# A change to a kernel

A Trainium2 kernel in Tile. Each change is traced through the code before it is run; then its result is given, and at the end why.

## The inputs

From the reference program:

~~~python
D_MODEL = 1024
BATCH = 1
SEQ = 256
DEPTH = 2
D_MIX = D_MODEL
HEAD_DIM = 64
N_FOX_HEADS = 4
N_GMLP_GROUPS = 4
N_NSA_HEADS = 4
N_NSA_KV = 1
N_POOL_GROUPS = 4
W_FOX = N_FOX_HEADS * HEAD_DIM
W_GMLP = N_GMLP_GROUPS * HEAD_DIM
W_NSA = N_NSA_HEADS * HEAD_DIM
W_POOL = N_POOL_GROUPS * HEAD_DIM
W_NSA_KV = N_NSA_KV * HEAD_DIM
IN_SPLITS = (W_FOX, W_FOX, W_FOX, N_FOX_HEADS, W_GMLP, W_GMLP, W_NSA, W_NSA_KV, W_NSA_KV, W_NSA_KV, W_NSA_KV, W_NSA_KV, W_NSA_KV, 3 * N_NSA_HEADS, W_POOL)
N_IN = 3 * W_FOX + N_FOX_HEADS + 2 * W_GMLP + W_NSA + 6 * W_NSA_KV + 3 * N_NSA_HEADS + W_POOL
D_FF = 2816
ROPE_THETA = 500000.0
ROPE_DIM = HEAD_DIM // 4
Q_BLOCK = 128
NSA_Q_BLOCK = 64
GMLP_CHUNK = 128
CMP_LEN = 32
CMP_STRIDE = 16
CMP_HIDDEN = 256
SEL_LEN = 64
SEL_TOP = 16
WINDOW = 512
POOL_SIZES = (2, 4, 8, 16)
FFN_RES_WEIGHT = 0.5
EPS = 1e-6
NEG_INF = -1e30
SEL_FORCE = 1e3
kernel_name = 'hybrid_fox_gmlp_nsa_pool_macaron'
F32 = jnp.float32
~~~

The reference program's inputs, by name, type and shape:

~~~text
x: float32 [1, 256, 1024]
ffn1_norm: float32 [2, 1024]
ffn1_w1: float32 [2, 1024, 2816]
ffn1_w3: float32 [2, 1024, 2816]
ffn1_w2: float32 [2, 2816, 1024]
mix_norm: float32 [2, 1024]
w_in: float32 [2, 1024, 2192]
w_out: float32 [2, 1024, 1024]
fox_f_bias: float32 [2, 4]
fox_q_norm: float32 [2, 64]
fox_k_norm: float32 [2, 64]
gmlp_v_norm: float32 [2, 256]
gmlp_w_s: float32 [2, 4, 128, 128]
gmlp_b_s: float32 [2, 4, 128]
nsa_q_norm: float32 [2, 64]
nsa_kc_norm: float32 [2, 64]
nsa_ks_norm: float32 [2, 64]
nsa_kw_norm: float32 [2, 64]
nsa_cmp_pos_k: float32 [2, 32, 64]
nsa_cmp_k_w1: float32 [2, 2048, 256]
nsa_cmp_k_w2: float32 [2, 256, 64]
nsa_cmp_pos_v: float32 [2, 32, 64]
nsa_cmp_v_w1: float32 [2, 2048, 256]
nsa_cmp_v_w2: float32 [2, 256, 64]
nsa_gate_bias: float32 [2, 12]
pool_w: float32 [2, 4, 64, 64]
pool_scale: float32 [2, 256]
ffn2_norm: float32 [2, 1024]
ffn2_w1: float32 [2, 1024, 2816]
ffn2_w3: float32 [2, 1024, 2816]
ffn2_w2: float32 [2, 2816, 1024]
~~~

## The kernel

This version passes the check below.

~~~python
from types import SimpleNamespace
import numpy as np
import concourse.bass as bass
import concourse.tile as tile
from concourse import mybir
from concourse._compat import with_exitstack
F32 = mybir.dt.float32
F32R = mybir.dt.float32r
AF = mybir.ActivationFunctionType
ALU = mybir.AluOpType
AX = mybir.AxisListType
PSUM = bass.MemoryType.PSUM
L = 2
T = 256
D = 1024
DFF = 2816
NM = DFF // 128
EPS = 1e-6
NEG = -1e30
NC = 15
_COLS = {}
_o = 0
for _n, _w in (("fq", 256), ("fk", 256), ("fv", 256), ("ff", 4), ("gu", 256), ("gv", 256), ("nq", 256),
               ("kc", 64), ("vc", 64), ("ks", 64), ("vs", 64), ("kw", 64), ("vw", 64), ("ng", 12), ("pz", 256)):
    _COLS[_n] = (_o, _w)
    _o += _w
NIN = _o
_GROUPS = {"A": ("kc", "vc", "gv"), "B": ("nq", "ks", "kw"), "D": ("fv", "vs", "vw", "ff", "ng"), "C": ("fq", "fk")}
_GW = {g: sum(_COLS[n][1] for n in ns) for g, ns in _GROUPS.items()}
_KORD = (2, 3, 6, 7, 4, 5, 0, 1)
def _offsets(items):
    at, o = {}, 0
    for n, w in items:
        at[n] = (o, w)
        o += w
    return at, o
_PAR, _NPAR = _offsets((("mix_g", 8), ("ffn2_g", 8), ("fgq", 1), ("fgk", 1), ("ngain", 384),
                        ("gvn", 256), ("bs", 256), ("bias16", 16), ("pos", 32), ("pscale", 2), ("kcn", 64),
                        ("cw2", 256), ("wsT", 512), ("pw", 256)))
_CON, _NCON = _offsets((("mask", 256),
                        ("rope", 64), ("crope", 32), ("cmask", 32), ("crow", 2), ("eighth", 14),
                        ("band", 1088), ("stack", 16)))
@with_exitstack
def tile_macaron(ctx, tc, xT, g0, const0, consts, params, w13, w2, wA, wB, wD, wC, wE, wcmp, wo, out):
    nc = tc.nc
    def pool(name, bufs, **kw):
        return ctx.enter_context(tc.tile_pool(name=name, bufs=bufs, **kw))
    const = pool("const", 1)
    raws = pool("raw", 3)
    spl = pool("spl", 4)
    tp = pool("tp", 15)
    wk = pool("wk", 2)
    at = pool("at", 6)
    w1p = pool("w1p", 1)
    s2p = pool("s2p", 15)
    pa = pool("pa", 4, space=PSUM)
    ph = pool("ph", 4, space=PSUM)
    def bank_a():
        a = pa.tile([128, 512], F32)
        return a
    def bank_h():
        h = ph.tile([128, 512], F32)
        return h
    def s2():
        s = s2p.tile([128, 512], F32)
        return s
    def halves(s):
        return s.rearrange("p (a n) -> p a n", a=2)
    def split(src, n, pieces=1, between=None, cuts=4):
        h = spl.tile([128, 2048], F32R)
        lo = spl.tile([128, 2048], F32R)
        r = raws.tile([128, 2048], F32)
        for q in range(pieces):
            if between is not None:
                between(q)
            c = slice(n * q // pieces, n * (q + 1) // pieces)
            nc.sync.dma_start(r[:, c], src[:, c])
            for i in range(q * cuts // pieces, (q + 1) * cuts // pieces):
                c = slice(n * i // cuts, n * (i + 1) // cuts)
                nc.scalar.activation(h[:, c], r[:, c], AF.Copy)
                nc.vector.tensor_tensor(lo[:, c], r[:, c], h[:, c].bitcast(F32), op=ALU.subtract)
        return h[:, :n], lo[:, :n]
    def split_scaled(src, scale, n=T):
        th = tp.tile([128, n], F32R)
        tl = tp.tile([128, n], F32R)
        if scale is None:
            nc.scalar.activation(th, src, AF.Copy)
            nc.vector.tensor_tensor(tl, src, th.bitcast(F32), op=ALU.subtract)
        else:
            nc.scalar.activation(th, src, AF.Copy, scale=scale)
            nc.vector.scalar_tensor_tensor(tl, src, scale, th.bitcast(F32), op0=ALU.mult, op1=ALU.subtract)
        return th, tl
    def mm3(o, wgt, mov, start, stop):
        nc.tensor.matmul(o, wgt[0], mov[0], start=start, stop=False)
        nc.tensor.matmul(o, wgt[0], mov[1], start=False, stop=False)
        nc.tensor.matmul(o, wgt[1], mov[0], start=False, stop=stop)
    nc.scalar.preload_act_table_set("silu_and_others")
    g0t = const.tile([128, 8 * L], F32)
    nc.sync.dma_start(g0t, g0)
    x = const.tile([128, 8, T], F32)
    c0t = const.tile([128, 384], F32)
    cst = const.tile([128, _NCON], F32)
    ident, tri1 = c0t[:, 0:128], c0t[:, 128:384]
    tri, ones = tri1[:, 0:128], tri1[:, 128:256]
    def C(name, p=128):
        o, w = _CON[name]
        return cst[0:p, o:o + w]
    mhalf = const.tile([128, 16], F32)
    nc.vector.memset(mhalf, -0.5)
    mask = C("mask")
    nkz = const.tile([128, 2, 2, 256], F32)
    fkz = const.tile([128, 2, 2, 256], F32)
    kcz = const.tile([128, 2, 16], F32)
    vbd = const.tile([128, 2, 128], F32)
    pcm = const.tile([128, 8, 32], F32)
    for tl0 in (nkz, fkz, kcz, vbd, pcm):
        nc.gpsimd.memset(tl0, 0.0)
    rope = C("rope").rearrange("p (a t c) -> p a t c", a=2, t=2)
    def inv_rms(ss, n, width, p=128):
        ms = wk.tile([128, 16], F32)
        nc.gpsimd.tensor_scalar(ms[:p, :width], ss, 1.0 / n, EPS, op0=ALU.mult, op1=ALU.add)
        iv = wk.tile([128, 16], F32)
        nc.gpsimd.tensor_tensor(iv[:p, :width], ms[:p, :width], mhalf[:p, :width], op=ALU.pow)
        return iv[:p, :width]
    class Norm:
        def __init__(self, gain, on_pool=False):
            self.gain, self.xs, self.sq, self.on_pool = gain, [], [], on_pool
        def chunk(self, k):
            self.xs.append(split_scaled(x[:, k, :], self.gain[:, k:k + 1]))
            if k % 2:
                j = s2()
                xk = x[:, k - 1:k + 1, :].rearrange("p a n -> p (a n)")
                if self.on_pool:
                    nc.gpsimd.tensor_tensor(j, xk, xk, op=ALU.mult)
                else:
                    nc.scalar.activation(j, xk, AF.Square)
                self.sq.append(j)
            if k % 4 == 3:
                b, a = self.sq.pop(), self.sq.pop()
                nc.gpsimd.tensor_tensor(a, a, b, op=ALU.add)
                self.sq.append(a)
        def rstd(self):
            a, b = self.sq
            nc.gpsimd.tensor_tensor(a, a, b, op=ALU.add)
            nc.gpsimd.tensor_tensor(a[:, 0:T], a[:, 0:T], a[:, T:2 * T], op=ALU.add)
            p = bank_h()
            for t in range(2):
                nc.tensor.matmul(p[:, t:t + 1], a[:, 128 * t:128 * t + 128], ones[:, 0:1], start=True, stop=True)
            ms = wk.tile([128, 2], F32)
            nc.vector.tensor_scalar(ms, p[:, 0:2], 1.0 / D, EPS, op0=ALU.mult, op1=ALU.add)
            rs = wk.tile([128, 2], F32)
            nc.gpsimd.tensor_tensor(rs, ms, mhalf[:, 0:2], op=ALU.pow)
            return rs
    def finish(k, acc, factor, norm):
        nc.vector.scalar_tensor_tensor(x[:, k, :], acc, factor, x[:, k, :], op0=ALU.mult, op1=ALU.add)
        if norm is not None:
            norm.chunk(k)
        else:
            nc.sync.dma_start(out[:, k, :], x[:, k, :])
    def bcast_rows(rstd):
        p = bank_h()
        for t in range(2):
            nc.tensor.transpose(p[:, 128 * t:128 * t + 128], rstd[:, t:t + 1].to_broadcast([128, 128]), ident)
        rb = wk.tile([128, T], F32)
        nc.vector.tensor_copy(rb, p[:, :T])
        return rb
    def ffn(l, f, norm, gain, at_step):
        accs = [halves(bank_a()) for _ in range(4)]
        hid, w2s = {}, {}
        st = {}
        def up(m, mid=None):
            if norm is None and m == 0:
                st["norm"] = Norm(g0t, True)
                def between(q):
                    nc.sync.dma_start(x[:, 2 * q:2 * q + 2, :], xT[:, 2 * q:2 * q + 2, :])
                    for k in (2 * q, 2 * q + 1):
                        st["norm"].chunk(k)
                h, lo = split(w13[l, f, m], 2048, 4, between)
            else:
                st.setdefault("norm", norm)
                h, lo = split(w13[l, f, m], 2048, 2 if m == 1 and norm is None else 1, cuts=4 if m < 3 else 2)
            if m % 2:
                w2s[m // 2] = split(w2[l, f, m // 2], 2048, cuts=4 if m < 3 else 2)
            for fn in at_step.get(m, ()):
                fn()
            hv = h.rearrange("p (k j f) -> p k j f", k=8, j=2)
            lv = lo.rearrange("p (k j f) -> p k j f", k=8, j=2)
            p = halves(bank_h())
            st[m] = p
            for k in range(8):
                if k == 4 and mid is not None:
                    mid()
                for j in range(2):
                    mm3(p[:, j, :], (hv[:, k, j, :], lv[:, k, j, :]), st["norm"].xs[k],
                        k == 0 and j == 0, k == 7 and j == 1)
        def act(m):
            hr = halves(s2())
            nc.vector.tensor_tensor(hr, st[m], st["rb"].unsqueeze(1).to_broadcast([128, 2, T]), op=ALU.mult)
            gt = hr[:, 0, :]
            nc.scalar.activation(gt, gt, AF.Silu)
            nc.vector.tensor_tensor(gt, gt, hr[:, 1, :], op=ALU.mult)
            hid[m] = split_scaled(gt, None)
        def down(m, half):
            h, lo = w2s[m // 2]
            for c in range(4 * half, 4 * half + 4):
                s = slice(D * (m % 2) + 128 * c, D * (m % 2) + 128 * c + 128)
                mm3(accs[c // 2][:, c % 2, :], (h[:, s], lo[:, s]), hid[m],
                    m == 0 and c % 2 == 0, m == NM - 1 and c % 2 == 1)
        late = [(m, 1) for m in range(NM - 4, NM)]
        def rows():
            st["rb"] = bcast_rows(st["rstd"])
            act(0)
            act(1)
        for m in range(NM):
            up(m, rows if m == 2 else None)
            if m == 1:
                st["rstd"] = st["norm"].rstd()
            if m == 2:
                down(0, 0)
                down(0, 1)
            if m > 1:
                act(m)
                down(m - 1, 0)
                if (m - 1, 1) not in late:
                    down(m - 1, 1)
        down(*late[0])
        down(*late[1])
        down(NM - 1, 0)
        nxt = None if gain is None else Norm(gain)
        for k in range(4):
            finish(k, accs[k // 2][:, k % 2, :], 0.5, nxt)
        down(*late[2])
        down(*late[3])
        for k in range(4, 8):
            finish(k, accs[k // 2][:, k % 2, :], 0.5, nxt)
        return nxt
    def mixer(l, norm, par):
        def Pm(name, p=128):
            o, w = _PAR[name]
            return par[0:p, o:o + w]
        xs = norm.xs
        oT = {}
        e = SimpleNamespace()
        def scales():
            e.rstd = norm.rstd()
            rs8 = wk.tile([128, 2, 14], F32)
            for t in range(2):
                nc.gpsimd.tensor_scalar(rs8[:, t, :], C("eighth"), e.rstd[:, t:t + 1], None, op0=ALU.mult)
            e.rs8 = rs8
        def project(wg, n):
            ps = [bank_a(), bank_a()]
            for q in range(2):
                h, lo = split(wg[q], 4 * n)
                for kk in range(4):
                    k = 4 * q + kk
                    s = slice(n * kk, n * kk + n)
                    for t in range(2):
                        tok = slice(128 * t, 128 * t + 128)
                        mm3(ps[t][:, :n], (xs[k][0][:, tok], xs[k][1][:, tok]), (h[:, s], lo[:, s]), k == 0, k == 7)
            return ps
        def head_scales(ps, nh, width, col):
            hs = wk.tile([128, 2, 8], F32)
            for t in range(2):
                sq = s2()
                nc.scalar.activation(sq[:, :width], ps[t][:, :width], AF.Square, scale=e.rstd[:, t:t + 1])
                nc.vector.tensor_reduce(hs[:, t, :nh], sq[:, :width].rearrange("p (h d) -> p h d", d=64),
                                        op=ALU.add, axis=AX.X)
            hi = wk.tile([128, 2, 8], F32)
            nc.gpsimd.tensor_scalar(hi[:, :, :nh], hs[:, :, :nh], 1.0 / 64, EPS, op0=ALU.mult, op1=ALU.add)
            hr = wk.tile([128, 2, 8], F32, name="hrt")
            nc.gpsimd.tensor_tensor(hr[:, :, :nh], hi[:, :, :nh],
                                    mhalf.rearrange("p (a b) -> p a b", a=2)[:, :, :nh], op=ALU.pow)
            ht = wk.tile([128, 2, 8], F32)
            nc.gpsimd.tensor_tensor(ht[:, :, :nh], hr[:, :, :nh], e.rs8[:, :, col:col + nh], op=ALU.mult)
            return ht
        def head_norm(ps, ht, nh, width):
            nt = [s2(), s2()]
            for t in range(2):
                nc.vector.tensor_tensor(nt[t][:, :width].rearrange("p (h d) -> p h d", d=64),
                                        ps[t][:, :width].rearrange("p (h d) -> p h d", d=64),
                                        ht[:, t, :nh].unsqueeze(2).to_broadcast([128, nh, 64]), op=ALU.mult)
            return nt
        def transposed(blocks):
            p = bank_h()
            for i, b in enumerate(blocks):
                nc.tensor.transpose(p[:, 128 * i:128 * i + 128], b, ident)
            return halves(p)
        def a_proj():
            e.pA = project(wA[l], 384)
        def a_evac():
            kcv = w1p.tile([128, 2, 192], F32)
            gv = halves(s2())
            for t in range(2):
                nc.scalar.activation(kcv[:, t, 0:128], e.pA[t][:, 0:128], AF.Copy, scale=e.rstd[:, t:t + 1])
                nc.vector.tensor_scalar(kcv[:, t, 128:192], e.pA[t][:, 0:64], e.rstd[:, t:t + 1], None, op0=ALU.mult)
                nc.scalar.activation(gv[:, t, :], e.pA[t][:, 128:384], AF.Gelu_apprx_tanh, scale=e.rstd[:, t:t + 1])
            e.kcv, e.gv = kcv, gv
        def cmp_windows():
            pk = transposed([e.kcv[:, t, 64 * a:64 * a + 128] for a in range(2) for t in range(2)])
            blk = halves(s2())[:, :, 0:16 * NC].rearrange("p a (s n) -> p a s n", n=NC)
            pos = Pm("pos").rearrange("p (a s) -> p a s", a=2)
            bhl = w1p.tile([128, 2, 16, 2 * NC], F32R)
            for a in range(2):
                for par2 in range(2):
                    rows = slice(64 * par2, 64 * par2 + 64)
                    src = pk[rows, a ^ par2, :].rearrange("p (n l) -> p l n", l=16)[:, par2::2, :]
                    for half in range(2):
                        pp = slice(8 * half, 8 * half + 8)
                        nc.vector.tensor_tensor(blk[rows, a, pp, :], src[:, :, half:half + NC],
                                                pos[rows, a, pp].unsqueeze(2).to_broadcast([64, 8, NC]), op=ALU.add)
                nc.scalar.activation(bhl[:, a, :, 0:NC], blk[:, a], AF.Copy)
                nc.vector.tensor_tensor(bhl[:, a, :, NC:2 * NC], blk[:, a], bhl[:, a, :, 0:NC].bitcast(F32),
                                        op=ALU.subtract)
            e.bhl = bhl
        def cmp_hidden(a):
            p = bank_h()
            for q in range(2):
                h, lo = split(wcmp[l, a, q], 2048)
                for s in range(8):
                    cs = slice(256 * s, 256 * s + 256)
                    nc.tensor.matmul(p[0:2 * NC, 0:256], e.bhl[:, a, 8 * q + s, :], h[:, cs],
                                     start=q == 0 and s == 0, stop=False)
                    nc.tensor.matmul(p[0:NC, 0:256], e.bhl[:, a, 8 * q + s, 0:NC], lo[:, cs],
                                     start=False, stop=q == 1 and s == 7)
            hid = wk.tile([32, 256], F32)
            nc.vector.tensor_copy(hid[0:2 * NC, :], p[0:2 * NC, 0:256])
            return hid
        def cmp_gelu(a, hid):
            p = bank_h().rearrange("p (h n) -> p h n", h=2)
            for hb in range(2):
                nc.tensor.matmul(p[:, hb, 0:NC], hid[0:2 * NC, 128 * hb:128 * hb + 128], C("stack", 2 * NC)[:, 0:NC],
                                 start=True, stop=True)
            if a == 0:
                ch = w1p.tile([128, 2, 16], F32)
                nc.scalar.activation(ch[:, :, 0:NC], p[:, :, 0:NC], AF.Gelu_apprx_tanh)
                e.ch = ch
            else:
                chv = w1p.tile([128, 2, 4, 32], F32)
                nc.gpsimd.memset(chv, 0.0)
                for hb in range(2):
                    e.gelu = nc.scalar.activation(chv[:, hb, :, 0:NC], p[:, hb, 0:NC].unsqueeze(1).to_broadcast([128, 4, NC]),
                                         AF.Gelu_apprx_tanh)
                e.chv = chv
        def cmp_out():
            cw2 = Pm("cw2").rearrange("p (a h d) -> p a h d", a=2, h=2)
            pv = bank_h()
            for hb in range(2):
                nc.tensor.matmul(pv[:, 0:64], e.chv[:, hb].rearrange("p g n -> p (g n)"), cw2[:, 1, hb, :],
                                 start=hb == 0, stop=hb == 1)
            for g in range(4):
                rows = slice(32 * g, 32 * g + 32)
                nc.vector.tensor_copy(vbd[rows, g // 2, 64 * (g % 2):64 * (g % 2) + 64], pv[rows, 0:64])
            pkc = bank_h()
            for hb in range(2):
                nc.tensor.matmul(pkc[0:NC, 0:64], e.ch[:, hb, 0:NC], cw2[:, 0, hb, :], start=hb == 0, stop=hb == 1)
            kss = wk.tile([128, 1], F32)
            kcn = w1p.tile([16, 128], F32)
            nc.scalar.activation(kcn[0:NC, 64:128], pkc[0:NC, 0:64], AF.Square, accum_out=kss[0:NC, :])
            kiv = inv_rms(kss[0:NC, :], 64, 1, NC)
            nc.vector.scalar_tensor_tensor(kcn[0:NC, 0:64], pkc[0:NC, 0:64], kiv, Pm("kcn", NC), op0=ALU.mult,
                                           op1=ALU.mult)
            cr = C("crope", NC).rearrange("p (a c) -> p a c", a=2)
            ct = w1p.tile([16, 32], F32)
            nc.vector.tensor_tensor(ct[0:NC, 0:16], kcn[0:NC, 0:16], cr[:, 0, :], op=ALU.mult)
            nc.vector.tensor_tensor(ct[0:NC, 16:24], kcn[0:NC, 8:16], cr[:, 1, 0:8], op=ALU.mult)
            nc.vector.tensor_tensor(ct[0:NC, 24:32], kcn[0:NC, 0:8], cr[:, 1, 8:16], op=ALU.mult)
            nc.vector.tensor_tensor(kcn[0:NC, 0:16], ct[0:NC, 0:16], ct[0:NC, 16:32], op=ALU.add)
            nc.vector.tensor_copy(kcn[0:NC, 64:128], kcn[0:NC, 0:64])
            e.kcn = kcn
        def cmp_keys():
            p = bank_h()
            nc.tensor.transpose(p[:, 0:NC], e.kcn[0:NC, :], ident[0:NC, 0:NC])
            for par2 in range(2):
                rows = slice(64 * par2, 64 * par2 + 64)
                nc.vector.tensor_copy(kcz[rows, par2, 0:NC], p[rows, 0:NC])
        def u_proj():
            h, lo = split(wE[l, 0], 2048)
            pu = halves(bank_h())
            for c in range(2):
                for k in range(8):
                    s = slice(256 * k + 128 * c, 256 * k + 128 * c + 128)
                    mm3(pu[:, c, :], (h[:, s], lo[:, s]), xs[k], k == 0, k == 7)
            e.pu = pu
        def u_evac():
            rb = bcast_rows(e.rstd)
            uT = halves(s2())
            nc.vector.tensor_tensor(uT, e.pu, rb.unsqueeze(1).to_broadcast([128, 2, 256]), op=ALU.mult)
            nc.scalar.activation(uT, uT, AF.Gelu_apprx_tanh)
            e.uT = uT
        def gate_norm():
            gsq = halves(s2())
            nc.scalar.activation(gsq, e.gv, AF.Square)
            gss = wk.tile([128, 8], F32)
            nc.vector.tensor_reduce(gss, gsq.rearrange("p t (g d) -> p (t g) d", d=64), op=ALU.add, axis=AX.X)
            giv = inv_rms(gss, 64, 8)
            gvn = halves(s2())
            nc.vector.tensor_tensor(gvn.rearrange("p t (g d) -> p (t g) d", d=64),
                                    e.gv.rearrange("p t (g d) -> p (t g) d", d=64),
                                    giv.unsqueeze(2).to_broadcast([128, 8, 64]), op=ALU.mult)
            nc.vector.tensor_tensor(gvn, gvn, Pm("gvn").unsqueeze(1).to_broadcast([128, 2, 256]), op=ALU.mult)
            wsT = s2().rearrange("p (g t) -> p g t", g=4)
            nc.vector.tensor_tensor(wsT, Pm("wsT").rearrange("p (g t) -> p g t", g=4),
                                    tri.unsqueeze(1).to_broadcast([128, 4, 128]), op=ALU.mult)
            e.gvn, e.wsT = gvn, wsT
        def gate_mix():
            pg = halves(bank_h())
            for g in range(4):
                rows = slice(64 * (g % 2), 64 * (g % 2) + 64)
                for t in range(2):
                    nc.tensor.matmul(pg[rows, g // 2, 128 * t:128 * t + 128], e.gvn[:, t, 64 * g:64 * g + 64],
                                     e.wsT[:, g, :], start=True, stop=True)
            go = halves(s2())
            bs = Pm("bs").rearrange("p (c n) -> p c n", c=2)
            for c in range(2):
                nc.vector.tensor_tensor(go[:, c, :].rearrange("p (t n) -> p t n", t=2),
                                        pg[:, c, :].rearrange("p (t n) -> p t n", t=2),
                                        bs[:, c, :].unsqueeze(1).to_broadcast([128, 2, 128]), op=ALU.add)
            nc.vector.tensor_tensor(go, go, e.uT, op=ALU.mult)
            for c in range(2):
                oT[2 + c] = split_scaled(go[:, c, :], None)
        def z_proj():
            h, lo = split(wE[l, 1], 2048)
            pz = halves(bank_h())
            for t in range(2):
                tok = slice(128 * t, 128 * t + 128)
                for k in range(8):
                    s = slice(256 * k, 256 * k + 256)
                    mm3(pz[:, t, :], (xs[k][0][:, tok], xs[k][1][:, tok]), (h[:, s], lo[:, s]), k == 0, k == 7)
            z = halves(s2())
            for t in range(2):
                nc.scalar.activation(z[:, t, :], pz[:, t, :], AF.Copy, scale=e.rstd[:, t:t + 1])
            e.z = z
        def pool_mix():
            band = C("band").rearrange("p (g n) -> p g n", g=4)
            pp = halves(bank_h())
            for g in range(4):
                o = pp[64 * (g % 2):64 * (g % 2) + 64, g // 2, :]
                zg = slice(64 * g, 64 * g + 64)
                nc.tensor.matmul(o[:, 0:128], e.z[:, 0, zg], band[:, g, 0:128], start=True, stop=False)
                nc.tensor.matmul(o[:, 128:256], e.z[:, 1, zg], band[:, g, 128:256], start=False, stop=False)
                nc.tensor.matmul(o[:, 128:144], e.z[:, 0, zg], band[:, g, 256:272], start=False, stop=True)
            po = halves(s2())
            nc.scalar.activation(po, pp, AF.Copy)
            e.po = po
        def pool_out():
            pw = Pm("pw").rearrange("p (c e) -> p c e", c=2)
            py = halves(bank_h())
            for c in range(2):
                nc.tensor.matmul(py[:, c, :], pw[:, c, :], e.po[:, c, :], start=True, stop=True)
            for c in range(2):
                oT[6 + c] = split_scaled(py[:, c, :], Pm("pscale")[:, c:c + 1])
        def b_proj():
            e.pB = project(wB[l], 384)
        def b_stats():
            e.hB = head_scales(e.pB, 6, 384, 8)
        def b_post():
            nt = head_norm(e.pB, e.hB, 6, 384)
            nqk = w1p.tile([128, 2, 448], F32)
            nq = nqk[:, :, 0:384].rearrange("p t (h d) -> p t h d", d=64)
            for t in range(2):
                nc.vector.tensor_tensor(nqk[:, t, 0:384], nt[t][:, 0:384], Pm("ngain"), op=ALU.mult)
            ra = w1p.tile([128, 2, 6, 16], F32)
            rc = w1p.tile([128, 2, 6, 16], F32)
            def tab(i, c0, c1):
                return rope[:, i, :, c0:c1].unsqueeze(2).to_broadcast([128, 2, 6, c1 - c0])
            nc.vector.tensor_tensor(ra, nq[:, :, :, 0:16], tab(0, 0, 16), op=ALU.mult)
            nc.vector.tensor_tensor(rc[:, :, :, 0:8], nq[:, :, :, 8:16], tab(1, 0, 8), op=ALU.mult)
            nc.vector.tensor_tensor(rc[:, :, :, 8:16], nq[:, :, :, 0:8], tab(1, 8, 16), op=ALU.mult)
            nc.vector.tensor_tensor(nq[:, :, :, 0:16], ra, rc, op=ALU.add)
            nc.vector.tensor_copy(nqk[:, :, 384:448], nqk[:, :, 256:320])
            e.nqk = nqk
        def keys(dst, p, scale):
            for par2 in range(2):
                rows = slice(64 * par2, 64 * par2 + 64)
                nc.scalar.activation(dst[rows, :, par2, :], p[rows], AF.Copy,
                                     scale=1.0 if scale is None else scale[rows])
        def b_heads():
            nqT = halves(s2())
            p = transposed([e.nqk[:, t, 128 * i:128 * i + 128] for i in range(2) for t in range(2)])
            nc.scalar.activation(nqT, p, AF.Copy)
            p = transposed([e.nqk[:, t, 256 + 64 * i:384 + 64 * i] for i in range(2) for t in range(2)])
            keys(nkz, p, None)
            e.nqT = nqT
        def d_proj():
            e.pD = project(wD[l], 400)
        def d_post():
            v = w1p.tile([128, 2, 384], F32)
            gl = w1p.tile([128, 2, 16], F32)
            for t in range(2):
                nc.vector.scalar_tensor_tensor(gl[:, t, :], e.pD[t][:, 384:400], e.rstd[:, t:t + 1], Pm("bias16"),
                                               op0=ALU.mult, op1=ALU.add)
                nc.scalar.activation(v[:, t, :], e.pD[t][:, 0:384], AF.Copy, scale=e.rstd[:, t:t + 1])
            e.v, e.gl = v, gl
        def gates():
            gate = w1p.tile([128, 2, 12], F32)
            with tc.issue_after(e.gelu.ins):
                tables = nc.scalar.preload_act_table_set("natural_log_exp_and_others")
            with tc.issue_after(tables.ins):
                nc.scalar.activation(gate, e.gl[:, :, 4:16], AF.Exp, scale=-1.0)
            nc.vector.tensor_scalar(gate, gate, 1.0, None, op0=ALU.add)
            nc.vector.reciprocal(gate, gate)
            zf = e.gl[:, :, 0:4]
            lf = w1p.tile([128, 2, 4], F32)
            nc.vector.scalar_tensor_tensor(lf, zf, -1.0, zf, op0=ALU.mult, op1=ALU.min)
            nc.scalar.activation(lf, lf, AF.Exp)
            nc.scalar.activation(lf, lf, AF.Ln, bias=1.0)
            nc.vector.scalar_tensor_tensor(lf, zf, 0.0, lf, op0=ALU.min, op1=ALU.subtract)
            e.lf, e.g4 = lf, gate.rearrange("p t (h b) -> p t h b", b=3)
        def forget_sums():
            pc = bank_h()
            nc.tensor.matmul(pc[:, 0:4], tri, e.lf[:, 0, :], start=True, stop=True)
            nc.tensor.matmul(pc[:, 4:8], ones, e.lf[:, 0, :], start=True, stop=False)
            nc.tensor.matmul(pc[:, 4:8], tri, e.lf[:, 1, :], start=False, stop=True)
            cc = wk.tile([128, 2, 4], F32)
            nc.vector.tensor_copy(cc.rearrange("p t h -> p (t h)"), pc[:, 0:8])
            ncc = wk.tile([128, 2, 4], F32)
            nc.vector.tensor_scalar(ncc.rearrange("p t h -> p (t h)"), pc[:, 0:8], -1.0, None, op0=ALU.mult)
            e.cc, e.ncc = cc, ncc
        def fox_bias(hh):
            b = s2()
            p = bank_h()
            for t in range(2):
                nc.tensor.transpose(p[:, 128 * t:128 * t + 128], e.ncc[:, t, hh:hh + 1].to_broadcast([128, 128]), ident)
            nc.vector.scalar_tensor_tensor(b[:, 0:128], p[:, 0:128], e.cc[:, 0, hh:hh + 1], mask[:, 128:256],
                                           op0=ALU.add, op1=ALU.add)
            nc.vector.scalar_tensor_tensor(b[:, 128:384], p[:, 0:256], e.cc[:, 1, hh:hh + 1], mask,
                                           op0=ALU.add, op1=ALU.add)
            return b[:, 0:128], b[:, 128:384]
        def c_proj():
            e.pC = project(wC[l], 512)
        def c_stats():
            e.hC = head_scales(e.pC, 8, 512, 0)
        def c_post():
            e.fqk = head_norm(e.pC, e.hC, 8, 512)
        def c_heads():
            fqT = halves(s2())
            p = transposed([e.fqk[t][:, 128 * i:128 * i + 128] for i in range(2) for t in range(2)])
            nc.scalar.activation(fqT, p, AF.Copy, scale=Pm("fgq"))
            p = transposed([e.fqk[t][:, 256 + 128 * i:384 + 128 * i] for i in range(2) for t in range(2)])
            keys(fkz, p, Pm("fgk"))
            e.fqT = fqT
        def cmp_scores():
            p = bank_h()
            for t in range(2):
                for pair in range(2):
                    o = 32 * (2 * t + pair)
                    nc.tensor.matmul(p[:, o:o + 32].rearrange("p (a n) -> p a n", a=2)[:, :, 0:NC],
                                     e.nqT[:, pair, 128 * t:128 * t + 128], kcz[:, :, 0:NC], start=True, stop=True)
            sc = w1p.tile([128, 2, 4, 16], F32)
            nc.vector.tensor_tensor(sc[:, :, :, 0:NC],
                                    p[:, 0:128].rearrange("p (t h n) -> p t h n", t=2, h=4)[:, :, :, 0:NC],
                                    C("cmask").rearrange("p (t n) -> p t n", t=2)[:, :, 0:NC].unsqueeze(2)
                                    .to_broadcast([128, 2, 4, NC]), op=ALU.add)
            sc8 = sc.rearrange("p t h n -> p (t h) n")[:, :, 0:NC]
            cmx = wk.tile([128, 8], F32)
            nc.vector.tensor_reduce(cmx, sc8, op=ALU.max, axis=AX.X)
            nc.vector.tensor_tensor(sc8, sc8, cmx.unsqueeze(2).to_broadcast([128, 8, NC]), op=ALU.subtract)
            nc.scalar.activation(sc8, sc8, AF.Exp)
            csm = wk.tile([128, 8], F32)
            nc.vector.tensor_reduce(csm, sc8, op=ALU.add, axis=AX.X)
            crv = wk.tile([128, 2, 4], F32)
            nc.vector.reciprocal(crv.rearrange("p t h -> p (t h)"), csm)
            nc.vector.tensor_tensor(crv, crv, e.g4[:, :, :, 0], op=ALU.mult)
            nc.vector.tensor_tensor(crv, crv, C("crow").unsqueeze(2).to_broadcast([128, 2, 4]), op=ALU.mult)
            nc.vector.tensor_tensor(pcm[:, :, 0:NC], sc8,
                                    crv.rearrange("p t h -> p (t h)").unsqueeze(2).to_broadcast([128, 8, NC]),
                                    op=ALU.mult)
        def cmp_weights():
            p = bank_h()
            for t in range(2):
                nc.tensor.transpose(p[:, 128 * t:128 * t + 128],
                                    pcm[:, 4 * t:4 * t + 4, :].rearrange("p h n -> p (h n)"), ident)
            pcT = w1p.tile([128, 256], F32)
            nc.scalar.activation(pcT, p[:, 0:256], AF.Copy)
            e.pcT = pcT
        def scores(jb):
            s = bank_h()
            nc.tensor.matmul(s[:, 0:128], jb.q()[:, 0:128], jb.k[:, 0:128], start=True, stop=True)
            nc.tensor.matmul(s[:, 128:384], jb.q()[:, 128:256], jb.k[:, 0:256], start=True, stop=True)
            bias = jb.bias()
            sn = s2()
            nm = at.tile([128, 2], F32)
            sm = at.tile([128, 2], F32)
            for t, c in enumerate((slice(0, 128), slice(128, 384))):
                nc.vector.tensor_tensor_reduce(out=sn[:, c], in0=s[:, c], in1=bias[t], op0=ALU.add, op1=ALU.min,
                                               scale=-1.0, scalar=3e38, accum_out=nm[:, t:t + 1])
                nc.scalar.activation(sn[:, c], sn[:, c], AF.Exp, scale=-1.0, bias=nm[:, t:t + 1],
                                     accum_out=sm[:, t:t + 1])
            jb.s, jb.sm = sn, sm
        def weights(jb):
            rv = at.tile([128, 2], F32)
            nc.vector.reciprocal(rv, jb.sm)
            if jb.branch is not None:
                nc.vector.tensor_tensor(rv, rv, e.g4[:, :, jb.hh, jb.branch], op=ALU.mult)
            for t, c in enumerate((slice(0, 128), slice(128, 384))):
                nc.vector.tensor_scalar(jb.s[:, c], jb.s[:, c], rv[:, t:t + 1], None, op0=ALU.mult)
            p = bank_h()
            for i in range(3):
                nc.tensor.transpose(p[:, 128 * i:128 * i + 128], jb.s[:, 128 * i:128 * i + 128], ident)
            pT = s2()
            nc.scalar.activation(pT[:, 0:384], p[:, 0:384], AF.Copy)
            jb.pT = pT
        def values(jb):
            if jb.first:
                e.acc = bank_a()
            rows = slice(64 * (jb.hh % 2), 64 * (jb.hh % 2) + 64)
            nc.tensor.matmul(e.acc[rows, 0:256], e.v[:, 0, jb.v:jb.v + 64], jb.pT[:, 0:256], start=jb.branch != 2,
                             stop=False)
            nc.tensor.matmul(e.acc[rows, 128:256], e.v[:, 1, jb.v:jb.v + 64], jb.pT[:, 256:384], start=False,
                             stop=jb.branch is None)
            if jb.done is not None and jb.branch is not None:
                nc.tensor.matmul(e.acc[:, 0:256], vbd[:, jb.hh // 2, :], e.pcT, start=False, stop=True)
            if jb.done is not None:
                oT[jb.done] = split_scaled(e.acc[:, 0:256], None)
        jobs = []
        for hh in range(4):
            for br in (1, 2):
                jobs.append(SimpleNamespace(
                    hh=hh, branch=br, q=lambda hh=hh: e.nqT[:, hh // 2, :], k=nkz[:, (br - 1) ^ (hh % 2), hh % 2, :],
                    bias=lambda: (mask[:, 128:256], mask), v=192 + 64 * br, first=hh % 2 == 0 and br == 1,
                    done=4 + hh // 2 if hh % 2 and br == 2 else None))
        for hh in range(4):
            jobs.append(SimpleNamespace(
                hh=hh, branch=None, q=lambda hh=hh: e.fqT[:, hh // 2, :], k=fkz[:, hh // 2, hh % 2, :],
                bias=lambda hh=hh: fox_bias(hh), v=64 * hh, first=hh % 2 == 0, done=hh // 2 if hh % 2 else None))
        def attention(i):
            if i < len(jobs):
                scores(jobs[i])
            if 0 <= i - 2 < len(jobs):
                weights(jobs[i - 2])
            if 0 <= i - 4 < len(jobs):
                values(jobs[i - 4])
        a_proj()
        u_proj()
        scales()
        a_evac()
        z_proj()
        cmp_windows()
        u_evac()
        gate_norm()
        b_proj()
        hk = cmp_hidden(0)
        b_stats()
        gate_mix()
        hv = cmp_hidden(1)
        cmp_gelu(0, hk)
        b_post()
        pool_mix()
        cmp_gelu(1, hv)
        d_proj()
        pool_out()
        cmp_out()
        d_post()
        b_heads()
        gates()
        for i in range(2):
            attention(i)
        c_proj()
        cmp_keys()
        forget_sums()
        c_stats()
        for i in range(2, 4):
            attention(i)
        cmp_scores()
        for i in range(4, 5):
            attention(i)
        c_post()
        cmp_weights()
        for i in range(5, 7):
            attention(i)
        c_heads()
        for i in range(7, len(jobs) + 4):
            attention(i)
        nxt = Norm(Pm("ffn2_g"))
        for d in range(2):
            accs = [halves(bank_a()), halves(bank_a())]
            for q in range(2):
                h, lo = split(wo[l, d, q], 2048)
                for c in range(4):
                    for kk in range(4):
                        s = slice(512 * kk + 128 * c, 512 * kk + 128 * c + 128)
                        mm3(accs[c // 2][:, c % 2, :], (h[:, s], lo[:, s]), oT[_KORD[4 * q + kk]],
                            q == 0 and kk == 0 and c % 2 == 0, q == 1 and kk == 3 and c % 2 == 1)
            for c in range(4):
                finish(4 * d + c, accs[c // 2][:, c % 2, :], 1.0, nxt)
        return nxt
    norm = None
    for l in range(L):
        par = const.tile([128, _NPAR], F32, name="par")
        steps = {2: [lambda: nc.sync.dma_start(par, params[l])]}
        if l == 0:
            steps[1] = [lambda: nc.sync.dma_start(c0t, const0)]
            steps[3] = [lambda: nc.sync.dma_start(cst, consts)]
        o, w = _PAR["mix_g"]
        norm = ffn(l, 0, norm, par[:, o:o + w], steps)
        norm = mixer(l, norm, par)
        norm = ffn(l, 1, norm, None if l == L - 1 else g0t[:, 8 * l + 8:8 * l + 16], {})
def _constants():
    f = np.float32
    s, t = np.arange(128)[:, None], np.arange(128)[None, :]
    c = {}
    c["mask"] = np.concatenate([np.zeros((128, 128)), np.where(t <= s, 0.0, NEG)], 1)
    first = np.concatenate([np.eye(128), s <= t, np.ones((128, 128))], 1).astype(f)
    inv = f(500000.0) ** (-np.arange(8, dtype=f) * f(2.0) / f(16))
    def tables(pos):
        ang = (pos.astype(f)[:, None] * inv[None, :]).astype(np.float64)
        return np.concatenate([np.cos(ang)] * 2, 1), np.concatenate([-np.sin(ang), np.sin(ang)], 1)
    co, si = tables(np.arange(T))
    c["rope"] = np.stack([co.reshape(2, 128, 16), si.reshape(2, 128, 16)]).transpose(2, 0, 1, 3).reshape(128, 64)
    end = np.arange(NC) * 16 + 31
    co, si = tables(end)
    c["crope"] = np.zeros((128, 32))
    c["crope"][:NC] = np.concatenate([co, si], 1)
    tok = (np.arange(2)[None, :] * 128 + np.arange(128)[:, None])
    cm = np.where(end[None, None, :] <= tok[:, :, None], 0.0, NEG)
    c["cmask"] = np.concatenate([cm, np.zeros((128, 2, 1))], 2).reshape(128, 32)
    c["crow"] = (tok >= 31).astype(f)
    c["eighth"] = np.tile(np.array([0.125] * 4 + [1.0] * 4 + [0.125] * 4 + [1.0] * 2), (128, 1))
    band = np.zeros((128, 4, 272))
    for g, win in enumerate((2, 4, 8, 16)):
        ss, tt = np.arange(T)[:, None], np.arange(T)[None, :]
        m = ((ss <= tt) & (ss > tt - win)) / np.minimum(tt + 1, win) - (ss == tt)
        band[:, g, 0:128] = m[0:128, 0:128]
        band[:, g, 128:256] = m[128:256, 128:256]
        band[:, g, 256:272] = m[0:128, 128:144]
    c["band"] = band.reshape(128, 1088)
    c["stack"] = np.zeros((128, 16))
    c["stack"][0:NC, 0:NC] = c["stack"][NC:2 * NC, 0:NC] = np.eye(NC)
    return first, np.concatenate([np.asarray(c[n], dtype=f).reshape(128, w) for n, (_, w) in _CON.items()], 1)
def _pack(a):
    f = np.float32
    a = {k: np.asarray(v) for k, v in a.items()}
    col = lambda g: g.reshape(L, -1, 128).transpose(0, 2, 1)
    rep = lambda g: np.broadcast_to(g[:, None, :], (L, 128, g.shape[-1]))
    p = {}
    p["mix_g"], p["ffn2_g"] = col(a["mix_norm"]), col(a["ffn2_norm"])
    p["fgq"] = np.tile(a["fox_q_norm"], (1, 2))[:, :, None]
    p["fgk"] = np.tile(a["fox_k_norm"], (1, 2))[:, :, None]
    p["ngain"] = rep(np.concatenate([np.tile(a["nsa_q_norm"], (1, 4)), a["nsa_ks_norm"], a["nsa_kw_norm"]], 1))
    p["gvn"] = rep(a["gmlp_v_norm"])
    p["bs"] = np.repeat(a["gmlp_b_s"].reshape(L, 2, 2, 128), 64, axis=2).transpose(0, 2, 1, 3)
    p["bias16"] = rep(np.concatenate([a["fox_f_bias"], a["nsa_gate_bias"]], 1))
    pos = np.stack([a["nsa_cmp_pos_k"], a["nsa_cmp_pos_v"]], 1)
    p["pos"] = pos.reshape(L, 2, 16, 2, 64).transpose(0, 3, 4, 1, 2)
    p["pscale"] = col(a["pool_scale"])
    p["kcn"] = rep(a["nsa_kc_norm"])
    cw2 = np.stack([a["nsa_cmp_k_w2"], a["nsa_cmp_v_w2"]], 1)
    p["cw2"] = cw2.reshape(L, 2, 2, 128, 64).transpose(0, 3, 1, 2, 4)
    p["wsT"] = a["gmlp_w_s"].transpose(0, 3, 1, 2)
    pw = np.zeros((L, 2, 64, 2, 2, 64), f)
    for e in range(2):
        pw[:, e, :, :, e, :] = a["pool_w"][:, e::2].transpose(0, 2, 1, 3)
    p["pw"] = pw
    params = np.concatenate([np.asarray(p[n], dtype=f).reshape(L, 128, w) for n, (_, w) in _PAR.items()], 2)
    rows = lambda w: w.reshape(L, 8, 128, -1).transpose(0, 2, 1, 3)
    w13, w2 = [], []
    for i in (1, 2):
        up = np.stack([a[f"ffn{i}_w1"], a[f"ffn{i}_w3"]], 1).reshape(L, 2, 8, 128, NM, 128)
        w13.append(up.transpose(0, 4, 3, 2, 1, 5).reshape(L, NM, 128, 2048))
        w2.append(a[f"ffn{i}_w2"].reshape(L, NM // 2, 2, 128, D).transpose(0, 1, 3, 2, 4).reshape(L, NM // 2, 128, 2048))
    win = {n: a["w_in"][:, :, o:o + w] for n, (o, w) in _COLS.items()}
    def group(names):
        w = rows(np.concatenate([win[n] for n in names], 2))
        return w.reshape(L, 128, 2, -1).transpose(0, 2, 1, 3)
    cw1 = np.stack([a["nsa_cmp_k_w1"], a["nsa_cmp_v_w1"]], 1).reshape(L, 2, 2, 8, 128, 256)
    wo = a["w_out"].reshape(L, 8, 128, 2, 512)[:, list(_KORD)].reshape(L, 2, 4, 128, 2, 512)
    x = a["x"][0]
    const0, consts = _constants()
    return {
        "xT": x.T.reshape(8, 128, T).transpose(1, 0, 2),
        "g0": a["ffn1_norm"].reshape(L, 8, 128).transpose(2, 0, 1).reshape(128, 16),
        "const0": const0,
        "consts": consts,
        "params": params,
        "w13": np.stack(w13, 1), "w2": np.stack(w2, 1),
        "wA": group(_GROUPS["A"]), "wB": group(_GROUPS["B"]), "wD": group(_GROUPS["D"]), "wC": group(_GROUPS["C"]),
        "wE": np.stack([rows(win["gu"]).reshape(L, 128, 2048), rows(win["pz"]).reshape(L, 128, 2048)], 1),
        "wcmp": cw1.transpose(0, 1, 2, 4, 3, 5).reshape(L, 2, 2, 128, 2048),
        "wo": wo.transpose(0, 4, 1, 3, 2, 5).reshape(L, 2, 2, 128, 2048),
    }
def kernel(**inputs):
    import concourse.bacc as bacc
    from concourse.bass_utils import run_bass_kernel_spmd
    nc = bacc.Bacc("TRN2", target_bir_lowering=False, num_devices=1)
    arrays, args = {}, []
    for name, a in _pack(inputs).items():
        a = np.ascontiguousarray(a)
        arrays[f"in_{name}_dram"] = a
        args.append(nc.dram_tensor(f"in_{name}_dram", a.shape, mybir.dt.from_np(a.dtype), kind="ExternalInput").ap())
    args.append(nc.dram_tensor("out_0_dram", (128, 8, T), F32, kind="ExternalOutput").ap())
    with tile.TileContext(nc) as tc:
        tile_macaron(tc, *args)
    r = run_bass_kernel_spmd(nc, [arrays], core_ids=[0])
    return np.ascontiguousarray(r.results[0]["out_0_dram"].transpose(2, 1, 0).reshape(1, T, D))
~~~

## The check

Each version is built for the chip and then run in the instruction-level simulator with its race detector on. The run must end, and the outputs must be finite and agree with the reference within bounds. A version can fail by a data race, a semaphore race, a deadlock, NaN or inf, wrong values, a read of memory that it has not written, or a refusal by the build. The simulator fills memory that was never written with NaN and refuses most reads of bytes that still belong to an earlier tile. Tile gives a tile its slot at its first write; tiles of one tag take their slots in the order in which the code first writes them, while other ready work may be reordered; a deadlock over slots is found when the kernel is built. The race detector takes semaphore waits and drains, with what follows from them, as order. Queue order serves between TensorE's matmuls and transposes, except in the row-tile case below; on another engine it does not order a compute instruction's write after an earlier compute instruction's read, whatever the distance. It also counts as data races, when nothing orders them, two engines on one PSUM bank and 32-partition quadrant, reads included; two matmuls from different row tiles of one tiling mode into one bank and quadrant; and two Pool instructions in which different Q7 cores both read or both write the same 16 partitions, the cores being counted from each operand's start partition. A wait on an engine's compute instruction covers its earlier compute instructions. Most reads of SBUF or PSUM bytes last written under another tensor's name are refused, padding included.

## Change 1, to the kernel above

~~~diff
--- before.py
+++ after.py
@@ -66,20 +66,20 @@
         return s
     def halves(s):
         return s.rearrange("p (a n) -> p a n", a=2)
-    def split(src, n, pieces=1, between=None, cuts=4):
+    def split(src, n, cuts=4, load=True):
         h = spl.tile([128, 2048], F32R)
         lo = spl.tile([128, 2048], F32R)
         r = raws.tile([128, 2048], F32)
-        for q in range(pieces):
-            if between is not None:
-                between(q)
-            c = slice(n * q // pieces, n * (q + 1) // pieces)
-            nc.sync.dma_start(r[:, c], src[:, c])
-            for i in range(q * cuts // pieces, (q + 1) * cuts // pieces):
-                c = slice(n * i // cuts, n * (i + 1) // cuts)
+        def part(a, b):
+            nc.sync.dma_start(r[:, a:b], src[:, a:b])
+            for i in range(a, b, n // cuts):
+                c = slice(i, min(i + n // cuts, b))
                 nc.scalar.activation(h[:, c], r[:, c], AF.Copy)
                 nc.vector.tensor_tensor(lo[:, c], r[:, c], h[:, c].bitcast(F32), op=ALU.subtract)
-        return h[:, :n], lo[:, :n]
+        if load:
+            part(0, n)
+            return h[:, :n], lo[:, :n]
+        return h[:, :n], lo[:, :n], part
     def split_scaled(src, scale, n=T):
         th = tp.tile([128, n], F32R)
         tl = tp.tile([128, n], F32R)
@@ -95,8 +95,12 @@
         nc.tensor.matmul(o, wgt[0], mov[1], start=False, stop=False)
         nc.tensor.matmul(o, wgt[1], mov[0], start=False, stop=stop)
     nc.scalar.preload_act_table_set("silu_and_others")
+    idle = const.tile([128, 256], F32)
+    nc.vector.memset(idle, 0.0)
+    hot = bank_h()
+    for _ in range(5):
+        nc.tensor.matmul(hot[:, :256], idle[:, :128], idle, start=True, stop=True)
     g0t = const.tile([128, 8 * L], F32)
-    nc.sync.dma_start(g0t, g0)
     x = const.tile([128, 8, T], F32)
     c0t = const.tile([128, 384], F32)
     cst = const.tile([128, _NCON], F32)
@@ -166,33 +170,49 @@
         return rb
     def ffn(l, f, norm, gain, at_step):
         accs = [halves(bank_a()) for _ in range(4)]
-        hid, w2s = {}, {}
+        first = norm is None
+        if first:
+            norm = Norm(g0t, True)
+        w13s, hid, w2s = {}, {}, {}
         st = {}
+        def w2_slot(i):
+            w2s[i] = split(w2[l, f, i], 2048, cuts=4 if i < 1 else 2)
+        def up_products(m, k):
+            h, lo = w13s[m]
+            for j in range(2):
+                c = slice(256 * k + 128 * j, 256 * k + 128 * j + 128)
+                mm3(st[m][:, j, :], (h[:, c], lo[:, c]), norm.xs[k], k == 0 and j == 0, k == 7 and j == 1)
+        def up_first():
+            parts = []
+            for m in range(2):
+                st[m] = halves(bank_h())
+                h, lo, part = split(w13[l, f, m], 2048, load=False)
+                w13s[m] = h, lo
+                parts.append(part)
+            for a, b in ((0, 1), (1, 2), (2, 4), (4, 6), (6, 8)):
+                nc.sync.dma_start(x[:, a:b, :], xT[:, a:b, :])
+                if a == 0:
+                    nc.sync.dma_start(g0t, g0)
+                for k in range(a, b):
+                    norm.chunk(k)
+                for part in parts:
+                    part(256 * a, 256 * b)
+                for k in range(a, b):
+                    for m in range(2):
+                        up_products(m, k)
+            for fn in at_step.get(1, ()):
+                fn()
         def up(m, mid=None):
-            if norm is None and m == 0:
-                st["norm"] = Norm(g0t, True)
-                def between(q):
-                    nc.sync.dma_start(x[:, 2 * q:2 * q + 2, :], xT[:, 2 * q:2 * q + 2, :])
-                    for k in (2 * q, 2 * q + 1):
-                        st["norm"].chunk(k)
-                h, lo = split(w13[l, f, m], 2048, 4, between)
-            else:
-                st.setdefault("norm", norm)
-                h, lo = split(w13[l, f, m], 2048, 2 if m == 1 and norm is None else 1, cuts=4 if m < 3 else 2)
+            w13s[m] = split(w13[l, f, m], 2048, cuts=4 if m < 3 else 2)
             if m % 2:
-                w2s[m // 2] = split(w2[l, f, m // 2], 2048, cuts=4 if m < 3 else 2)
+                w2_slot(m // 2)
             for fn in at_step.get(m, ()):
                 fn()
-            hv = h.rearrange("p (k j f) -> p k j f", k=8, j=2)
-            lv = lo.rearrange("p (k j f) -> p k j f", k=8, j=2)
-            p = halves(bank_h())
-            st[m] = p
+            st[m] = halves(bank_h())
             for k in range(8):
-                if k == 4 and mid is not None:
+                if k == (3 if first else 4) and mid is not None:
                     mid()
-                for j in range(2):
-                    mm3(p[:, j, :], (hv[:, k, j, :], lv[:, k, j, :]), st["norm"].xs[k],
-                        k == 0 and j == 0, k == 7 and j == 1)
+                up_products(m, k)
         def act(m):
             hr = halves(s2())
             nc.vector.tensor_tensor(hr, st[m], st["rb"].unsqueeze(1).to_broadcast([128, 2, T]), op=ALU.mult)
@@ -211,10 +231,15 @@
             st["rb"] = bcast_rows(st["rstd"])
             act(0)
             act(1)
+            if first:
+                w2_slot(0)
         for m in range(NM):
-            up(m, rows if m == 2 else None)
+            if not (first and m < 2):
+                up(m, rows if m == 2 else None)
+            elif m == 0:
+                up_first()
             if m == 1:
-                st["rstd"] = st["norm"].rstd()
+                st["rstd"] = norm.rstd()
             if m == 2:
                 down(0, 0)
                 down(0, 1)
~~~

### Trace

1. The diff, hunk by hunk.
 - `split`: loses `pieces`/`between`, gains `load` and an inner `part(a, b)`. It touches the `h` and `lo` tags (4 slots each) and `r` (3 slots).
 - Prologue: adds `idle` [128,256] in `const` and a `ph` bank `hot` with five matmuls. The `g0t` load is removed there.
 - `ffn`: `norm` is created early; `w13s`, `w2_slot`, `up_products` and `up_first` are new; `x` and `g0t` load in `up_first`.
 - `up`: uses these helpers, and `mid` runs at k = 3 when `first`.
 - `rows`: adds `w2_slot(0)` when `first`.
 - Main loop: skips `up` for m = 0, 1 when `first`, and calls `up_first` at m = 0.

2. Does `part` cover every column of `h`, `lo`, `r`? For `load=True`, n = 2048, cuts 4 gives 0, 512, 1024, 1536; cuts 2 gives two pieces of 1024. For `project`, n = 1536, 1600, 2048 give steps 384, 400, 512, all exact. In `up_first` the step is 512: (0,1) gives 0:256 through `min(i + n // cuts, b)`; (1,2) gives 256:512; (2,4) gives 512:1024; (4,6) and (6,8) follow likewise. The five ranges tile 0:2048, and each chunk k reads 256k:256k+256, written by the `part` call immediately before it. No column is missed or doubled.

3. Is the weight layout unchanged? `_pack` orders w13 columns as (k, j, f), so element (k, j) starts at 256k + 128j. `up_products` slices `256 * k + 128 * j`, the same place that the old rearranged view addressed. For k = 7, j = 1 it ends at 2048.

4. Who writes `idle` and `hot`? `nc.vector.memset(idle, 0.0)` fills all 256 columns; the matmuls read `idle[:, :128]` and `idle`. Output `hot[:, :256]` is fp32, 1 KiB within one bank, with start and stop set. K, M = 128 and N = 256 are legal for TensorE. `hot` is never read, so its unwritten half is harmless. Five writes on the same engine and same row tile keep queue order. Their zero results enter no other tile.

5. Does `idle` fit SBUF? In bytes per partition: spl 8 × 8192 = 65536; raw 24576; tp 30 × 1024 = 30720; s2p 15 × 2048 = 30720; subtotal 151552. Const: 64 + 8192 + 1536 + 6016 + 64 + 4096 + 4096 + 128 + 1024 + 1024 + 8224 (par, padded) = 34464, plus idle 1024 = 35488. w1p: 1536 + 3840 + 128 + 1024 + 512 + 128 + 3584 + 768 + 768 + 3072 + 128 + 96 + 32 + 512 + 1024 = 17152. wk: 2 × 2816 = 5632, counting small tiles as 32 bytes. at: 3 tags × 6 × 32 = 576. Total 210400. The Trainium skill, in its SBUF page, leaves about 208 KiB after the descriptor scratch. About 2,400 bytes remain.

6. Is `g0t` loaded before its first read? In trip a = 0, `nc.sync.dma_start(g0t, g0)` precedes `norm.chunk(0)`, which reads `gain[:, 0:1]`. The write is traced before the read, so Tile emits the wait. The first call is layer 0, f = 0; later reads use the persistent tile. `x[:, a:b, :]` is likewise loaded before each chunk, covering 0 to 8.

7. Are `ones` and `ident` available? They live in `c0t`, whose load is `steps[1]`. The loop no longer calls `up(1)`, but `up_first` ends by running `at_step.get(1, ())`. `norm.rstd()` at m = 1 comes after that and reads `ones[:, 0:1]`; `bcast_rows` comes later still. `steps[2]` and `steps[3]` remain in `up(2)` and `up(3)`. Nothing was hung on step 0.

8. Does interleaving m = 0 and m = 1 damage PSUM accumulation? At k = 0, j = 0 of m = 0, `start` clears that bank's bits; j = 1 then finds clear bits and overwrites its own columns. Then m = 1 does the same in another bank. The PSUM page of the Trainium skill confines the clearing to the bank and quadrants written, so neither group clears the other. At k = 4 all matmuls add without start; at k = 7, j = 1, stop closes. Each element sums in its former k order.

9. Can the `ph` slots lock? First writes run: hot, st[0], st[1], the rstd bank, st[2], the bcast bank. Four are occupied at rstd; st[2] takes the one freed after hot's matmuls. The bcast bank at k = 3 needs the rstd bank free: its reader is the VectorE `tensor_scalar` into `ms`, which depends only on earlier PE work. `rs` derives from that too. `act(0)` and `act(1)` then release st[0] and st[1] before st[3]. No wait points forward.

10. Can the weight slots lock? `h`/`lo` order is w13[0], w13[1], w13[2], w2[0]: exactly four. w13[3] takes a slot released after `up_first`, w2[1] another. w2[0] is last read by `down(1, 1)` at m = 2, before `up(3)`. Raw tile 4, for w2[0], reuses a raw slot whose readers are casts of m = 0. At m = 5, live weights are at most w2[2] and w13[5], plus releases already earned by earlier PE instructions. The chain runs backward only.

11. Is `w2s[0]` present in both cases? When `first`, `rows` at k = 3 of `up(2)` calls `w2_slot(0)`, and `down(0, 0)` follows `up(2)`. Otherwise `up(1)` calls `w2_slot(0)`. Index 1 upward comes from odd m, up to `w2_slot(10)` at m = 21. `st["rb"]` is set before either act.

12. Do other tags change pressure? tp holds eight xs pairs, plus hid[0], hid[1], hid[2]: eleven of 15. s2 tiles arise at odd chunks as before, with squares on Pool and no early consumer. `norm` is rebound before any closure runs, and `finish` uses `nxt`. No new engine gains PSUM or cast duties.

13. The riskiest new access is the part-by-part fill of two weight tiles with two PSUM groups open together; separate banks and the exact 256k slices close it. SBUF is slim, with about 2.4 KiB left. No fault was met in order, slots, coverage or values, so the forecast is a pass.

Verdict before the run: it passes the check (chance of passing: 90 in 100).

### Result

The version passed the check.

## Why change 1 passed

A near version read memory that it had not written, or went out of bounds:

~~~text
RuntimeError: Attempt to read data for sbuf tensor c0t_96 (id: 9) accessed memory that's uninitialized
~~~

From that version to this one:

~~~diff
--- before.py
+++ after.py
@@ -201,4 +201,6 @@
                     for m in range(2):
                         up_products(m, k)
+            for fn in at_step.get(1, ()):
+                fn()
         def up(m, mid=None):
             w13s[m] = split(w13[l, f, m], 2048, cuts=4 if m < 3 else 2)
@@ -713,5 +715,5 @@
         steps = {2: [lambda: nc.sync.dma_start(par, params[l])]}
         if l == 0:
-            steps[2].insert(0, lambda: nc.sync.dma_start(c0t, const0))
+            steps[1] = [lambda: nc.sync.dma_start(c0t, const0)]
             steps[3] = [lambda: nc.sync.dma_start(cst, consts)]
         o, w = _PAR["mix_g"]
~~~

The change could most easily have broken at the load of `c0t`. The loop no longer calls `up` for m = 0 or 1 in the first ffn, so `for fn in at_step.get(m, ())` never sees m = 1 there. The tail of `up_first`, `for fn in at_step.get(1, ()):`, runs the lambda in `steps[1]`, which writes `c0t`. Only afterwards, at m = 1, does `rstd()` read `ones[:, 0:1]`, a view of `c0t`. `bcast_rows` reads `ident` later still.

The near version lacked that tail and put the load at the front of `steps[2]`. That list runs inside `up(2)`, which the code writes after `rstd()`. Its message names `c0t_96` as uninitialized; the first such read is likely the `ones` operand of the `rstd` matmul. The deciding rule comes from the code and the message: the write must be traced before the read, because Tile cannot make a read wait for a write that comes later in the program.

Elsewhere, the five `part` ranges tile columns 0 to 2048. The interleaved groups of m = 0 and m = 1 sit in separate banks, so neither `start` clears the other's bits, as the Trainium skill's PSUM page states.

On a chip. No chip run of this version is shown, and a pass in the simulator leaves that open.

The trace in hindsight. The forecast was right. Step 7 decided it: it saw that `up(1)` is skipped, found the call at the end of `up_first`, and placed `rstd()` after it. The near version's message confirms that this was the real risk.

Step 12 is false in "no early consumer": `chunk` at k = 3 already pops two squares and runs `nc.gpsimd.tensor_tensor(a, a, b, op=ALU.add)`, and again at k = 7. The outcome is unaffected.

The recount of step 5 agrees: 210400 bytes, with about 2,400 left. The pass settles the open doubts over space in the build and over slots in steps 9 and 10.

To carry over. When a restructured loop skips some trips, list every callback keyed to those trips and check that each load it performs is still written in the program before the first read of its tile, views such as `ones` and `ident` included.
